# A change to a kernel

A Trainium2 kernel in raw Bass. Each change is traced through the code before it is run; then its result is given, and at the end why.

## The inputs

From the reference program:

~~~python
D_MODEL = 1024
BATCH = 1
SEQ = 512
DEPTH = 1
N_META = 16
BLOCK_Q = 128
A_HEADS = 8
A_HEAD_DIM = 64
A_WIDTH = A_HEADS * A_HEAD_DIM
IDX_HEADS = 8
IDX_DIM = 64
TOPK_MAX = 256
B_HEADS = 8
B_NOPE = 64
B_ROPE = 32
B_V = 64
B_WIDTH = B_HEADS * B_V
Q_LORA = 256
KV_LORA = 128
ROPE_THETA = 10000.0
REL_BUCKETS = 32
REL_MAX_DIST = 128
D_MIX = A_WIDTH + B_WIDTH
IN_SPLITS = (
    A_WIDTH,
    A_WIDTH,
    A_WIDTH,
    A_WIDTH,
    IDX_HEADS * IDX_DIM,
    IDX_DIM,
    IDX_HEADS,
    Q_LORA,
    KV_LORA,
    B_ROPE,
    B_WIDTH,
)
D_IN = sum(IN_SPLITS)
IN_OFFSETS = tuple(int(v) for v in np.cumsum(IN_SPLITS)[:-1])
ALPHA = (2.0 * DEPTH) ** 0.25
BETA = (8.0 * DEPTH) ** -0.25
LN_EPS = 1e-5
RMS_EPS = 1e-6
NEG = float(np.finfo(np.float32).min)
kernel_name = "hymba_dsa_mla_deepnorm"
_drawn_inputs = setup_inputs
def setup_inputs(seed: int = 0) -> dict:
    key = jax.random.key(seed)
    ks = jax.random.split(key, 16)
    f32 = jnp.float32
    nrm = lambda k, shape: jax.random.normal(k, shape, dtype=f32)
    return {
        "x": nrm(ks[0], (BATCH, SEQ, D_MODEL)),
        "meta_tokens": nrm(ks[1], (N_META, D_MODEL)),
        "ln_emb_g": 1.0 + 0.02 * nrm(ks[2], (D_MODEL,)),
        "ln_emb_b": 0.02 * nrm(ks[3], (D_MODEL,)),
        "w_in": nrm(ks[4], (DEPTH, D_MODEL, D_IN)) * D_MODEL ** -0.5,
        "w_uq": nrm(ks[5], (DEPTH, Q_LORA, B_HEADS * (B_NOPE + B_ROPE))) * Q_LORA ** -0.5,
        "q_norm_g": 1.0 + 0.02 * nrm(ks[6], (DEPTH, Q_LORA)),
        "w_ukv": nrm(ks[7], (DEPTH, KV_LORA, B_HEADS * (B_NOPE + B_V))) * KV_LORA ** -0.5,
        "kv_norm_g": 1.0 + 0.02 * nrm(ks[8], (DEPTH, KV_LORA)),
        "rel_bias": 0.2 * nrm(ks[9], (REL_BUCKETS, A_HEADS)),
        "w_out": nrm(ks[10], (DEPTH, D_MIX, D_MODEL)) * (D_MIX ** -0.5) * BETA,
        "ln_post_g": 1.0 + 0.02 * nrm(ks[11], (DEPTH, D_MODEL)),
        "ln_post_b": 0.02 * nrm(ks[12], (DEPTH, D_MODEL)),
    }
def setup_inputs(seed=0):
    import zlib
    import numpy as np
    out = dict(_drawn_inputs(seed))
    spreads = {}
    factors = {'ln_emb_g': 2.732,
     'ln_emb_b': 2.824,
     'q_norm_g': 8.0,
     'kv_norm_g': 8.0,
     'rel_bias': 8.0,
     'ln_post_g': 2.829,
     'ln_post_b': 2.887}
    for name, (base, spread) in spreads.items():
        noise = np.random.default_rng([zlib.crc32(name.encode()), seed]).standard_normal(out[name].shape)
        drawn = base * np.exp(spread * noise) if base else spread * noise
        out[name] = __import__('jax').numpy.asarray(drawn.astype(out[name].dtype))
    for name, factor in factors.items():
        out[name] = (out[name] * factor).astype(out[name].dtype)
    return out
~~~

## The kernel

This version passes the check below. Parts that the changes do not touch are left out, as marked.

~~~python
import math
from contextlib import ExitStack
import concourse.bass as bass
import concourse.mybir as mybir
import numpy as np
F32 = mybir.dt.float32
F32R = mybir.dt.float32r
BF16 = mybir.dt.bfloat16
ALU = mybir.AluOpType
ACT = mybir.ActivationFunctionType
AX_X = mybir.AxisListType.X
P = 128
D = 1024
DC = D // P
META = 16
NQ = 512
T = META + NQ
QT = NQ // P
TILES = [(4, META), (0, P), (1, P), (2, P), (3, P)]
CUT = (512, 512, 512, 320)
HEADS = 8
HD = 64
PAIRS = HEADS // 2
ROPE = 32
QL = 256
KVL = 128
TOPK = 128
PICKED = TOPK - META
ROUNDS = PICKED // 8
SWAP = [*range(16, 32), *range(16)]
BUCKETS = 32
ALPHA = 2.0 ** 0.25
LN_EPS = 1e-5
RMS_EPS = 1e-6
SCALE_A = HD ** -0.5
SCALE_B = (HD + ROPE) ** -0.5
SCALE_W = HEADS ** -0.5
MASKED = -float(2.0 ** 100)
FUTURE = -1e38
TAKEN = -3.4e38
QA, KA, VA, GA, QI, KI, WI, CQ, CKV, KPE, GB = 0, 512, 1024, 1536, 2048, 2560, 2624, 2632, 2888, 3016, 3048
CHUNKS = [(128 * j, min(128, T - 128 * j)) for j in range(5)]
NK = [META + 128 * (i + 1) for i in range(QT)]
POFF = [0, 144, 416, 816]
PW = 1344
SOFF = [800, 0, 1024, 272]
UNITS = [[3, 1, 0], [2]]
CO = [0, 512, 912, 1184, 1328]
IOFF = [896, 1024, 512, 0]
IW = 1280
VECW = 656
RING = 4
RAW = 3
BLOCKS = [("cq", 0), ("cq", 1), ("ckv", 0), ("kk", 0), ("qi", 0), ("qi", 1), ("gate", 0), ("gate", 1), ("qi", 2),
# ... lines 55 to 59 left out
EXTRA = [("out", 4), ("out", 5)]
NB = {b: n for n, b in enumerate(BLOCKS)}
UPQ = [(("uv", 0), 4), (("uqk", 2), 0), (("uqk", 2), 2), (("uqk", 2), 4)]
UPK = [(("uv", 0), 6), (("uv", 0), 7), (("uqk", 2), 6), (("uqk", 2), 7)]
SLOT, PREV = [], []
# ... lines 65 to 74 left out
LOW_BY_DVE = [b in (("out", 0), ("out", 2), ("out", 4)) for b in BLOCKS]
HIGH_BY_DVE = [b in (("cq", 0), ("cq", 1)) for b in BLOCKS]
def last_reader(b):
    kind, n = BLOCKS[b]
    return {"ckv": ("ckv", 0, 1), "kk": ("kk", 0, 1),
            "uqpe": ("qpe", 1, 0), "uv": ("kn", 1, 1), "uqk": ("kn", 3, 1), "va": ("va", n // 2, 4),
            "ka": ("ka", n, 1), "out": ("out", n, 3)}.get(kind, (kind, n, 0))
def schedule():
    order, loaded = [], [0]
    def need(block, extra=0):
        while loaded[0] < len(BLOCKS) and (loaded[0] <= NB[block] or extra):
            prev = PREV[loaded[0]]
            if (prev is not None and ("J",) + last_reader(prev) not in order
                    or BLOCKS[loaded[0]] in EXTRA and ("S", 2 * HEADS - 1) not in order):
                assert loaded[0] > NB[block], (block, BLOCKS[prev])
                break
            extra -= loaded[0] > NB[block]
            order.append(("W", loaded[0]))
            loaded[0] += 1
    def job(kind, n=0, m=0, extra=1):
        block = {"cq": ("cq", 1), "ckv": ("ckv", 0), "kk": ("kk", 0), "qpe": ("uqpe", 0), "uv": ("uv", 0),
                 "qn": UPQ[n % PAIRS][0], "kn": UPK[n % PAIRS][0], "va": ("va", 2 * n + 1)}.get(kind, (kind, n))
        need(block)
        order.append(("J", kind, n, m))
        need(block, extra)
# ... lines 100 to 105 left out
    for m in range(2):
        job("kk", 0, m)
        order.append(("RES", 2 + m))
    order.append(("SS", 0))
    job("qi", 0)
    order.append(("RES", 4))
    order.append(("SS", 1))
# ... lines 113 to 118 left out
    def pick(count):
        for _ in range(min(count, len(halves))):
            order.append(("TOPK", *halves.pop(0)))
    for h in range(HEADS):
# ... lines 123 to 126 left out
            job(*(("gate", 1), ("qi", 2), ("gate", 2), ("qi", 3), ("gate", 3), ("gate", 4), ("gate", 5))[h])
        if h == 0:
            order.append(("RES", 7))
        if h in (4, 6):
            order.append(("CAST", h // 2 - 2))
    job("qpe", 0)
    pick(2)
    job("gate", 6)
    job("qpe", 1)
    order.append(("KPE",))
    pick(3)
    job("gate", 7)
    for t in range(5):
        job("uv", 0, t)
# ... lines 141 to 146 left out
    va = [(g, t) for g in range(2) for t in range(5)][1:]
    outs = [(g, t) for g in range(4) for t in range(QT)]
    for g in range(2 * HEADS):
        p = (g % HEADS) // 2
        more = p + 1 < PAIRS
        if g < HEADS:
            jobs = [("va", *va.pop(0)) for _ in range((1, 1, 1, 1, 2, 1, 2, 0)[g])]
            if g % 2 and more:
                jobs = [("qn", p + 1)] + jobs + [("kn", p + 1, 0), ("kn", p + 1, 1)]
            if g == HEADS - 1:
# ... lines 157 to 161 left out
        values = [("PV", (g - 3) // 2)] if g >= 3 and g % 2 else []
# ... lines 163 to 171 left out
                job(*jobs.pop(0))
        order.append(("R", g))
        if g < HEADS:
            pick((1, 2, 1, 2, 2, 2, 1, 2)[g])
        if g == HEADS - 1:
            assert not halves
            order += [("MASK",), ("BIAS",)]
        for n, j in enumerate(jobs):
            if g >= HEADS and more and n == 1:
                order += values
            job(*j, extra=int(j[0] == "out"))
        if g:
            order += [("TP", g - 1), ("TQ", g - 1)]
        need(BLOCKS[0], 2)
        if HEADS + 1 <= g < HEADS + 5:
            order.append(("MIX", 4 + g - HEADS - 1))
        if g == 2 * HEADS - 2:
            order += [("MIX", 0), ("MIX", 1)]
    for _ in range(2):
        job("out", *outs.pop(0))
    order += [("TP", 2 * HEADS - 1), ("TQ", 2 * HEADS - 1), ("MIX", 2)]
    while outs:
        job("out", *outs.pop(0))
    order.append(("PV", HEADS - 1))
# ... lines 196 to 208 left out
ORDER = schedule()
JOBS = [s[1:] for s in ORDER if s[0] == "J"]
NJ = {j: n for n, j in enumerate(JOBS)}
EMPTY = {"cq": (1, 0), "ckv": (1, 0), "kk": (4, 2), "qi": (2, 2), "gate": (1, 0), "qpe": (0, 2), "uv": (1, 0),
         "qn": (1, 1), "kn": (1, 1), "va": (1, 0), "qa": (2, 2), "ka": (4, 4), "out": (0, 1)}
BY_ACT, BY_DVE = [0], [0]
for _j in JOBS:
    BY_ACT.append(BY_ACT[-1] + EMPTY[_j[0]][0])
    BY_DVE.append(BY_DVE[-1] + EMPTY[_j[0]][1])
BLOCK_OF = {"cq": lambda n, m: [("cq", 0), ("cq", 1)], "ckv": lambda n, m: [("ckv", 0)],
            "kk": lambda n, m: [("kk", 0)], "qpe": lambda n, m: [("uqpe", 0)], "uv": lambda n, m: [("uv", 0)],
            "qn": lambda n, m: [UPQ[n][0]], "kn": lambda n, m: [UPK[n][0]],
            "va": lambda n, m: [("va", 2 * n), ("va", 2 * n + 1)]}
MIXED = [s[1] for s in ORDER if s[0] == "MIX"]
LAST_JOB = [NJ[last_reader(_b)] for _b in range(len(BLOCKS))]
LAST_IN_JOB = max(n for n, j in enumerate(JOBS) if j[0] != "out")
TOPK_HALF = [(3,), (0, 1, 2)]
def build(nc, x, meta, ln_emb_g, ln_emb_b, rel_bias, ln_post_g, ln_post_b, weights, gains, onehot, cos_t,
          sin_t, out):
    vec_dram = nc.dram_tensor("bias_vector", (HEADS, VECW), F32, kind="Internal").ap()
    bias_dram = nc.dram_tensor("bias_by_distance", (HEADS, P, VECW), F32, kind="Internal").ap()
    ctx = ExitStack()
    with ctx:
        def sb(name, shape, dt=F32, into=None):
            return (into or ctx).enter_context(nc.sbuf_tensor(name, shape, dt))
        def sem(name):
            return ctx.enter_context(nc.semaphore(name))
# ... lines 236 to 241 left out
        pr = sb("pr", [P, 2, PW])
        pt = sb("pt", [P, 2, PW])
# ... lines 244 to 253 left out
        ident = sb("ident", [P, P])
# ... lines 255 to 269 left out
        qg, kvg = gain[:, 2 * DC:2 * DC + 2], gain[:, 2 * DC + 2:2 * DC + 3]
# ... lines 271 to 275 left out
            k_b = sb("k_b", [96, 2, T], into=latent)
            q_b = sb("q_b", [96, 2, NQ], into=latent)
            cqh = sb("cqh", [P, 2, NQ], F32R, latent)
            cql = sb("cql", [P, 2, NQ], F32R, latent)
            ckh = sb("ckh", [P, T], F32R, latent)
            ckl = sb("ckl", [P, T], F32R, latent)
            qpe = sb("qpe", [P, 2, NQ], into=latent)
            cos_sb = sb("cos_sb", [P, T], into=latent)
            sin_sb = sb("sin_sb", [P, T], into=latent)
# ... lines 285 to 296 left out
        cq_t, ckv_t = latent_t[:, 0:2 * NQ].rearrange("p (c n) -> p c n", c=2), latent_t[:, 2 * NQ:2 * NQ + T]
        rq, rkv = latent_t[:, 2 * NQ + T:3 * NQ + T], tmp[:, :, :].rearrange("p a n -> p (a n)")[:, 0:T]
# ... lines 299 to 304 left out
        ps_s = ctx.enter_context(nc.psum_tensor("ps_s", [P, 1536], F32))
        ps_t = ctx.enter_context(nc.psum_tensor("ps_t", [P, 1024], F32))
        ps_o = ctx.enter_context(nc.psum_tensor("ps_o", [P, 512], F32))
        ps_j = ctx.enter_context(nc.psum_tensor("ps_j", [P, 2, 512], F32))
# ... lines 309 to 311 left out
        tab_in = sem("tab_in")
# ... lines 313 to 321 left out
        w_low = sem("w_low")
# ... lines 323 to 326 left out
        res_done = sem("res_done")
        zeroed = sem("zeroed")
        stats = sem("stats")
        root = sem("root")
# ... lines 331 to 343 left out
        job_mm = sem("job_mm")
        job_act = sem("job_act")
        job_dve = sem("job_dve")
        rope_t = sem("rope_t")
        ss_mm = sem("ss_mm")
        rms_r = sem("rms_r")
        normed = sem("normed")
        low_act = sem("low_act")
        low_dve = sem("low_dve")
        wi_mm = sem("wi_mm")
        wi_cp = sem("wi_cp")
        i_mm = sem("i_mm")
# ... lines 356 to 364 left out
        t_mm = sem("t_mm")
        t_act = sem("t_act")
        t_dve = sem("t_dve")
        o_mm = sem("o_mm")
        o_mix = sem("o_mix")
# ... lines 370 to 375 left out
        kp = sem("kp")
        squared = sem("squared")
        rope_m = sem("rope_m")
        def hbank(c):
            return (ps_s[:, 512:1024], ps_o[:, :], ps_t[:, 512:1024], ps_s[:, 1024:1536])[c % 4]
        def vec_bank(n):
            return (ps_s[0:HEADS, 0:512], ps_t[0:HEADS, P:P + VECW - 512])[n]
        def mixed(low_, c):
            if c < 4:
                return (hl if low_ else hh)[:, c, 0:NQ]
            return (mbl if low_ else mbh)[:, c - 4, :]
        def cells(buf, b):
            kind = BLOCKS[b][0]
            rows = 4 if kind == "uqpe" else DC
            cols = {"kk": HD + ROPE + HEADS}.get(kind, P)
            return buf[:, 0:rows, 0:cols]
        def raw_of(b):
            return cells(raw[:, b % RAW, :, :], b)
        def ring_of(high, b):
            buf, slot = (wh if high else wl), SLOT[b]
            if slot >= RING:
                buf, slot = (wxh if high else wxl), slot - RING
            return cells(buf[:, :, slot * P:slot * P + P], b)
        def low_made(eng, b):
            eng.wait_ge(w_low, max(LOW_BY_DVE[:b + 1].count(False), 2))
            if any(LOW_BY_DVE[:b + 1]):
                eng.wait_ge(w_low_dve, LOW_BY_DVE[:b + 1].count(True))
        def slot_free(eng, b):
            if PREV[b] is not None:
                eng.wait_ge(job_mm, LAST_JOB[PREV[b]] + 1)
            if SLOT[b] >= RING:
                eng.wait_ge(s_neg, 4 * HEADS)
        def high_made(eng, b):
            if HIGH_BY_DVE[b]:
                eng.wait_ge(w_high_dve, HIGH_BY_DVE[:b + 1].count(True))
            else:
                eng.wait_ge(w_high, HIGH_BY_DVE[:b + 1].count(False))
        def low_part(eng, b, done):
            high_made(eng, b)
            slot_free(eng, b)
            eng.tensor_tensor(ring_of(False, b), raw_of(b), ring_of(True, b).bitcast(F32),
                              ALU.subtract).then_inc(done, 1)
        def high_part(act, b):
            act.wait_ge(raw_in[b % RAW], 16 * (b // RAW + 1))
            slot_free(act, b)
            act.activation(ring_of(True, b), raw_of(b), ACT.Copy).then_inc(w_high, 1)
        def q_free(act, kind, n):
            if kind == "qi" and n >= 2:
                act.wait_ge(i_mm, 3 * (2 * n - 2))
            if kind == "qa":
                act.wait_ge(i_mm, 3 * HEADS)
                if n >= 2:
                    act.wait_ge(s_mm, 2 * (HEADS + 2 * n - 2))
        def k_free(act, n):
            if n:
                act.wait_ge(s_mm, 2 * (HEADS + 2 * n))
            else:
                act.wait_ge(s_mm, 2 * HEADS)
                act.wait_ge(job_mm, NJ["kn", PAIRS - 1, 1] + 1)
                act.wait_ge(rope_t, 2)
                act.wait_ge(low_dve, 3)
                act.wait_ge(kp, 5)
                act.wait_ge(qpe_in, 32 * PAIRS)
        block = ctx.enter_context(nc.Block())
        @block.sync
        def _(sp):
# ... lines 442 to 447 left out
            for b in range(len(BLOCKS)):
# ... lines 449 to 454 left out
                if b == 3:
                    sp.wait_ge(x_t, 1)
                    sp.dma_start(emb_g, ln_emb_g.partition_broadcast(P)).then_inc(emb_in, 16)
                    sp.dma_start(emb_b, ln_emb_b.partition_broadcast(P)).then_inc(emb_in, 16)
            sp.wait_ge(t_mm, 6 * HEADS)
            sp.dma_start(post_g, ln_post_g[0].partition_broadcast(P)).then_inc(post_in, 16)
            sp.dma_start(post_b, ln_post_b[0].partition_broadcast(P)).then_inc(post_in, 16)
            for t in range(QT):
                for s, done in ((slice(CUT[t], D), y_done), (slice(0, CUT[t]), y_pool)):
# ... lines 464 to 467 left out
        def _(pool):
# ... lines 469 to 482 left out
            for stage, *arg in ORDER:
# ... lines 484 to 493 left out
                elif stage == "RES":
# ... lines 495 to 497 left out
                    if arg[0] % 2 == 0:
                        pool.tensor_tensor(res[:, t, :], res[:, t, :], emb_g, ALU.mult).then_inc(res_done, 1)
                    else:
                        pool.wait_ge(res_done, 2 * t + 1)
                        pool.tensor_tensor(res[:, t, :], res[:, t, :], emb_b, ALU.add).then_inc(res_done, 1)
                elif stage == "ZERO":
                    pool.wait_ge(res_done, 2 * QT)
                    for k in range(2):
                        for j in range(1, 5):
# ... lines 507 to 524 left out
        def _(act):
            def spread_bias(h):
                src = bass.AP(bias_dram.tensor, h * P * VECW, [[VECW - 1, P], [1, T]])
                act.dma_start(bias[:, h, :], src).then_inc(bias_in[h], 16)
# ... lines 529 to 551 left out
            for stage, *arg in ORDER:
# ... lines 553 to 555 left out
                elif stage == "J":
# ... lines 557 to 599 left out
                    elif kind == "va":
# ... lines 601 to 603 left out
                            act.wait_ge(i_add, 4)
                        act.activation(v_a[0:r, m, 256 * n:256 * n + 256], bank[0:r, 0:256],
                                       ACT.Copy).then_inc(job_act, 1)
                    elif kind == "ka":
                        k_free(act, n)
                        for e in range(2):
                            for v in range(2):
                                act.activation(ks[HD * v:HD * v + HD, e, v, 264 * m:264 * m + 264],
                                               bank[HD * e:HD * e + HD, 0:264], ACT.Copy).then_inc(job_act, 1)
                elif stage == "BIAS":
                    act.wait_ge(rep_out, 16)
                    act.wait_ge(s_mm, 2 * HEADS)
                    act.wait_ge(job_mm, NJ["kn", PAIRS - 1, 1] + 1)
                    act.wait_ge(rope_t, 2)
                    act.wait_ge(low_dve, 3)
                    act.wait_ge(kp, 5)
                    act.wait_ge(qpe_in, 32 * PAIRS)
                    spread_bias(0)
# ... lines 622 to 659 left out
                elif stage == "X":
                    g = arg[0]
                    k = g % 2
                    for n, i in enumerate(UNITS[0] + UNITS[1]):
                        act.wait_ge(s_neg, 2 * g + (1 if n < 3 else 2))
                        if n == 0 and 2 <= g <= HEADS:
                            act.wait_ge(t_mm, 3 * (g - 1))
                        if n == 0 and g >= 2:
                            act.wait_ge(r_done, 2 * (g - 1))
                        if n == 0 and g < 2:
# ... lines 670 to 677 left out
                elif stage == "TP":
                    g = arg[0]
                    k = g % 2
                    act.wait_ge(t_mm, 3 * g + 1)
                    if g >= 2:
                        act.wait_ge(o_mm, g // 2)
                    act.activation(pt[:, k, 0:512], ps_t[:, 0:512], ACT.Copy).then_inc(t_act, 1)
                elif stage == "TQ":
                    g = arg[0]
                    k = g % 2
                    act.wait_ge(t_mm, 3 * g + 3)
                    act.activation(pt[:, k, CO[2] + META:CO[2] + META + 256], ps_o[:, 0:256], ACT.Copy)
                    act.activation(pt[:, k, CO[3] + META:CO[3] + META + P], ps_o[:, 256:384],
                                   ACT.Copy).then_inc(t_act, 1)
                elif stage == "MIX":
                    c = arg[0]
                    act.wait_ge(o_mix, PAIRS + 1 + c if c < 4 else c - 3)
                    if c < 4:
                        act.wait_ge(job_mm, LAST_IN_JOB + 1)
# ... lines 697 to 709 left out
        def _(dve):
# ... lines 711 to 755 left out
            for stage, *arg in ORDER:
# ... lines 757 to 759 left out
                elif stage == "J":
# ... lines 761 to 779 left out
                    elif kind in ("qi", "qa"):
                        for e in range(2):
                            dve.wait_ge(job_act, BY_ACT[j] + e + 1)
                            dve.scalar_tensor_tensor(out=qs[HD:P, n % 2, e, :], in0=bank[HD * e:HD * e + HD, :],
                                                     scalar=SCALE_A, in1=qs[0:HD, n % 2, e, :].bitcast(F32),
                                                     op0=ALU.mult, op1=ALU.subtract).then_inc(job_dve, 1)
                    elif kind == "qpe":
                        dve.wait_ge(tab_in, 32)
                        dve.wait_ge(low_dve, 3)
                        if n:
                            dve.wait_ge(rope_t, n)
                        dve.stream_shuffle(tmp[:, 1, :], bank, SWAP).then_inc(job_dve, 1)
                        dve.tensor_tensor(tmp[:, 0, :], bank, cos_sb[:, META:T], ALU.mult).then_inc(job_dve, 1)
                        dve.wait_ge(job_dve, BY_DVE[j + 1])
# ... lines 794 to 813 left out
                    elif kind == "out":
# ... lines 815 to 820 left out
                        else:
                            dve.wait_ge(job_dve, BY_DVE[NJ["out", n - 4, m] + 1])
                            dve.tensor_tensor(y, y, bank[:, 0:256], ALU.add).then_inc(job_dve, 1)
                elif stage == "NORM" and arg[0] == 0:
                    dve.wait_ge(root, 6)
                    dve.reciprocal(rq, rq).then_inc(rms_r, 1)
                    dve.wait_ge(rms_r, 1)
                    for c in range(2):
                        dve.scalar_tensor_tensor(out=cq_t[:, c, :], in0=cq_t[:, c, :], scalar=qg[:, c:c + 1], in1=rq,
                                                 op0=ALU.mult, op1=ALU.mult).then_inc(normed, 1)
                elif stage == "NORM":
                    dve.wait_ge(root, 8)
                    dve.reciprocal(rkv, rkv).then_inc(rms_r, 1)
                    dve.wait_ge(rms_r, 2)
                    dve.scalar_tensor_tensor(out=ckv_t, in0=ckv_t, scalar=kvg[:, 0:1], in1=rkv, op0=ALU.mult,
                                             op1=ALU.mult).then_inc(normed, 1)
                elif stage == "CAST" and arg[0] == 0:
                    for c in range(2):
                        dve.wait_ge(low_act, c + 1)
                        dve.tensor_tensor(cql[:, c, :], cq_t[:, c, :], cqh[:, c, :].bitcast(F32),
                                          ALU.subtract).then_inc(low_dve, 1)
                elif stage == "CAST":
                    dve.wait_ge(low_act, 3)
                    dve.tensor_tensor(ckl[:, :], ckv_t, ckh[:, :].bitcast(F32), ALU.subtract).then_inc(low_dve, 1)
                elif stage == "KPE":
                    k0, k1 = k_b[HD:HD + ROPE, 0, :], k_b[HD:HD + ROPE, 1, :]
                    dve.wait_ge(job_act, BY_ACT[NJ["kk", 0, 1] + 1])
                    dve.wait_ge(tab_in, 32)
                    dve.stream_shuffle(k0, k1, SWAP).then_inc(kp, 1)
                    dve.wait_ge(kp, 1)
                    dve.tensor_tensor(k1, k1, cos_sb[HD:HD + ROPE, :], ALU.mult).then_inc(kp, 1)
                    dve.tensor_tensor(k0, k0, sin_sb[HD:HD + ROPE, :], ALU.mult).then_inc(kp, 1)
                    dve.wait_ge(kp, 3)
                    dve.tensor_tensor(k0, k0, k1, ALU.add).then_inc(kp, 1)
                    dve.wait_ge(kp, 4)
                    dve.tensor_copy(k1, k0).then_inc(kp, 1)
                elif stage == "I":
                    h = arg[0]
                    if h == 0:
# ... lines 860 to 893 left out
                elif stage == "S":
# ... lines 895 to 898 left out
                    if g >= 2:
                        dve.wait_ge(e_done, 4 * (g - 1))
                    if g >= HEADS:
                        dve.wait_ge(t_mm, 3 * (g - 1))
                    n = 0
                    for u, tiles in enumerate(UNITS):
                        dve.wait_ge(s_mm, 2 * g + u + 1)
# ... lines 906 to 927 left out
                elif stage == "TP":
# ... lines 929 to 931 left out
                        dve.wait_ge(zeroed, 8)
                    if g >= 2:
                        dve.wait_ge(o_mm, g // 2)
                    dve.wait_ge(t_mm, 3 * g + 2)
                    dve.tensor_copy(pt[:, k, CO[1] + META:CO[1] + META + 384], ps_t[:, 512:896])
                    sm = ps_t[0:META, 896:1024].rearrange("p (i c) -> p i c", i=QT)[:, :, META:2 * META]
                    for i in range(QT):
# ... lines 939 to 977 left out
        def _(pe):
# ... lines 979 to 991 left out
            def spread(c):
                for t in range(QT):
                    last = pe.transpose(hbank(c)[:, t * P:(t + 1) * P], res[:, t, c * P:(c + 1) * P], ident[:, :])
                last.then_inc(x_t, 1)
# ... lines 996 to 999 left out
            def passes(dst, weights, states, rows, flip=False, ready=None, part=(True, True)):
                (wa, wb), (ha, hb) = weights, states
                n, count = 0, 3 * len(rows)
                for r in rows:
                    if ready:
                        ready(r)
                    for w, h in ((wa, ha), (wa, hb), (wb, ha)):
                        a, b = (h(r), w(r)) if flip else (w(r), h(r))
                        last = pe.matmul(dst, a, b, start=n == 0 and part[0], stop=n == count - 1 and part[1])
                        n += 1
                return last
            def both(high, low_, f):
                return (lambda r: f(high, r)), (lambda r: f(low_, r))
            def output_part(n, m, start, end):
                high, low_, s = wh, wl, SLOT[NB["out", n]] * P
                if s >= RING * P:
                    high, low_, s = wxh, wxl, s - RING * P
                base = 4 if n < 4 else 0
                def ready(i):
                    pe.wait_ge(mix_h, MIXED.index(base + i) + 1)
                    pe.wait_ge(mix_l, MIXED.index(base + i) + 1)
                dst = ps_j[:, NJ["out", n, m] % 2, 0:256].rearrange("p (a n) -> p a n", a=2)
                return passes(dst, both(high, low_, lambda x, i: x[:, 2 * i:2 * i + 2, s:s + P]),
                              both(False, True, lambda x, i: mixed(x, base + i)[:, m * P:m * P + P]), range(start, end),
                              flip=True, ready=ready if n in (0, 4, 5) and m == 0 else None, part=(start == 0, end == 4))
            for stage, *arg in ORDER:
# ... lines 1026 to 1033 left out
                elif stage == "J":
                    kind, n, m = arg
                    j = NJ[kind, n, m]
                    bank = ps_j[:, j % 2, :]
                    b = max(NB[x] for x in BLOCK_OF.get(kind, lambda n, m, k=kind: [(k, n)])(n, m))
                    first = min(NB[x] for x in BLOCK_OF.get(kind, lambda n, m, k=kind: [(k, n)])(n, m))
                    if kind == "cq":
                        if n == 0:
# ... lines 1042 to 1089 left out
                    elif kind in ("qpe", "qn"):
                        if kind == "qpe" and n == 0:
                            pe.wait_ge(low_act, 2)
                            pe.wait_ge(low_dve, 2)
                        row = 2 * n if kind == "qpe" else UPQ[n][1]
                        last = passes(bank, both(wh, wl, lambda x, c: x[:, row + c, s:s + P]),
                                      both(cqh, cql, lambda x, c: x[:, c, :]), range(2))
# ... lines 1097 to 1099 left out
                    elif kind == "uv":
                        t0, r = CHUNKS[m]
                        if m == 0:
                            pe.wait_ge(low_act, 3)
                            pe.wait_ge(low_dve, 3)
                        last = passes(bank[0:r, :].rearrange("p (a n) -> p a n", a=4),
                                      both(wh, wl, lambda x, c: x[:, 0:4, s:s + P]),
                                      both(ckh, ckl, lambda x, c: x[:, t0:t0 + r]), range(1), flip=True)
# ... lines 1108 to 1190 left out
                elif stage == "TP":
                    g = arg[0]
                    src = pr[:, g % 2, :]
                    pe.wait_ge(scaled, 4 * g + 4)
                    if g:
                        pe.wait_ge(t_act, 2 * g)
                    for i in range(QT):
                        last = pe.transpose(ps_t[:, i * P:(i + 1) * P], src[:, POFF[i]:POFF[i] + P], ident[:, :])
                    last.then_inc(t_mm, 1)
                    if g:
                        pe.wait_ge(t_dve, g)
# ... lines 1202 to 1204 left out
                    for i in range(QT):
                        a = POFF[i] + P * (i + 1)
                        last = pe.transpose(ps_t[0:META, 896 + 32 * i:928 + 32 * i], src[96:P, a:a + META],
                                            ident[96:P, 96:P])
                    last.then_inc(t_mm, 1)
                elif stage == "TQ":
                    g = arg[0]
                    src = pr[:, g % 2, :]
                    if g == 0:
                        pe.wait_ge(wi_cp, 1)
                    elif g % 2 == 0:
                        pe.wait_ge(o_mix, g // 2)
                    for n, (i, j) in enumerate([(2, 2), (3, 2), (3, 3)]):
                        a = POFF[i] + P * j
                        last = pe.transpose(ps_o[:, n * P:(n + 1) * P], src[:, a:a + P], ident[:, :])
                    last.then_inc(t_mm, 1)
                elif stage == "PV":
                    n = arg[0]
                    v = v_b if n < PAIRS else v_a
# ... lines 1224 to 1226 left out
                    else:
                        pe.wait_ge(o_mix, n)
                    if n == PAIRS:
                        pe.wait_ge(job_act, BY_ACT[NJ["va", 1, 4] + 1])
                    pe.wait_ge(t_act, 4 * n + 4)
                    pe.wait_ge(t_dve, 2 * n + 2)
                    for j, (t0, r) in enumerate(CHUNKS):
                        q0 = max(0, P * j - META)
# ... lines 1235 to 1245 left out
    for b, (kind, n) in enumerate(BLOCKS):
# ... lines 1247 to 1250 left out
        elif kind in ("uqpe", "uv", "uqk"):
# ... lines 1252 to 1269 left out
def tables():
    half = BUCKETS // 2
    k = np.arange(VECW)
    dist = np.maximum(np.where(k <= T, NK[-1] - P - k, NK[-1] - P + VECW - k), 0)
    far = half + (np.log(np.maximum(dist, 1).astype(np.float32) / np.float32(half))
                  / np.float32(math.log(128 / half)) * np.float32(BUCKETS - half)).astype(np.int32)
    bucket = np.where(dist < half, dist, np.minimum(far, BUCKETS - 1))
    onehot = (np.arange(BUCKETS)[:, None] == bucket[None, :]).astype(np.float32)
    freq = np.float32(10000.0) ** (-np.arange(0, ROPE, 2, dtype=np.float32) / np.float32(ROPE))
    ang = np.arange(T, dtype=np.float32)[None, :] * freq.astype(np.float32)[:, None]
    cos, sin = np.cos(ang), np.sin(ang)
    return onehot, np.tile(np.concatenate([cos, cos]), (4, 1)), np.tile(np.concatenate([-sin, sin]), (4, 1))
NAMES = ["x", "meta_tokens", "ln_emb_g", "ln_emb_b", "rel_bias", "ln_post_g", "ln_post_b"]
def kernel(**inputs):
# ... lines 1284 to 1293 left out
    args = [nc.dram_tensor(n, a.shape, mybir.dt.from_np(a.dtype), kind="ExternalInput").ap()
            for n, a in arrays.items()]
    out = nc.dram_tensor("out", (1, NQ, D), F32, kind="ExternalOutput").ap()
# ... lines 1297 to 1300 left out
~~~

## The check

Each version is built for the chip and then run in the instruction-level simulator with its race detector on. The run must end, and the outputs must be finite and agree with the reference within bounds. A version can fail by a data race, a semaphore race, a deadlock, NaN or inf, wrong values, a read of memory that it has not written, or a refusal by the build. The simulator fills memory that was never written with NaN and refuses most reads of bytes that still belong to an earlier tile.

## Change 1, to the kernel above

~~~diff
--- before.py
+++ after.py
@@ -106,6 +106,7 @@
     for m in range(2):
         job("kk", 0, m)
         order.append(("RES", 2 + m))
+    order.append(("SWAP",))
     order.append(("SS", 0))
     job("qi", 0)
     order.append(("RES", 4))
@@ -127,14 +128,17 @@
             job(*(("gate", 1), ("qi", 2), ("gate", 2), ("qi", 3), ("gate", 3), ("gate", 4), ("gate", 5))[h])
         if h == 0:
             order.append(("RES", 7))
-        if h in (4, 6):
-            order.append(("CAST", h // 2 - 2))
+        if h == 1:
+            order.append(("KPE",))
+        if h in (3, 5):
+            order.append(("SCALE", h // 2 - 1))
+        if h in (5, 6):
+            order.append(("CAST", h - 5))
     job("qpe", 0)
-    pick(2)
+    pick(1)
     job("gate", 6)
     job("qpe", 1)
-    order.append(("KPE",))
-    pick(3)
+    pick(5)
     job("gate", 7)
     for t in range(5):
         job("uv", 0, t)
@@ -150,7 +154,7 @@
         p = (g % HEADS) // 2
         more = p + 1 < PAIRS
         if g < HEADS:
-            jobs = [("va", *va.pop(0)) for _ in range((1, 1, 1, 1, 2, 1, 2, 0)[g])]
+            jobs = [("va", *va.pop(0)) for _ in range((1, 1, 2, 0, 2, 1, 2, 0)[g])]
             if g % 2 and more:
                 jobs = [("qn", p + 1)] + jobs + [("kn", p + 1, 0), ("kn", p + 1, 1)]
             if g == HEADS - 1:
@@ -172,16 +176,19 @@
                 job(*jobs.pop(0))
         order.append(("R", g))
         if g < HEADS:
-            pick((1, 2, 1, 2, 2, 2, 1, 2)[g])
+            pick(1)
         if g == HEADS - 1:
+            pick(1)
             assert not halves
             order += [("MASK",), ("BIAS",)]
-        for n, j in enumerate(jobs):
-            if g >= HEADS and more and n == 1:
-                order += values
+        for j in jobs:
             job(*j, extra=int(j[0] == "out"))
+        if g < HEADS and g % 2:
+            pick(1)
         if g:
-            order += [("TP", g - 1), ("TQ", g - 1)]
+            order += [("TP", g - 1), ("J", "tq", g - 1, 0)]
+        if g >= HEADS and more:
+            order += values
         need(BLOCKS[0], 2)
         if HEADS + 1 <= g < HEADS + 5:
             order.append(("MIX", 4 + g - HEADS - 1))
@@ -189,7 +196,7 @@
             order += [("MIX", 0), ("MIX", 1)]
     for _ in range(2):
         job("out", *outs.pop(0))
-    order += [("TP", 2 * HEADS - 1), ("TQ", 2 * HEADS - 1), ("MIX", 2)]
+    order += [("TP", 2 * HEADS - 1), ("J", "tq", 2 * HEADS - 1, 0), ("MIX", 2)]
     while outs:
         job("out", *outs.pop(0))
     order.append(("PV", HEADS - 1))
@@ -210,7 +217,7 @@
 JOBS = [s[1:] for s in ORDER if s[0] == "J"]
 NJ = {j: n for n, j in enumerate(JOBS)}
 EMPTY = {"cq": (1, 0), "ckv": (1, 0), "kk": (4, 2), "qi": (2, 2), "gate": (1, 0), "qpe": (0, 2), "uv": (1, 0),
-         "qn": (1, 1), "kn": (1, 1), "va": (1, 0), "qa": (2, 2), "ka": (4, 4), "out": (0, 1)}
+         "qn": (1, 1), "kn": (1, 1), "va": (1, 0), "qa": (2, 2), "ka": (4, 4), "out": (0, 1), "tq": (2, 0)}
 BY_ACT, BY_DVE = [0], [0]
 for _j in JOBS:
     BY_ACT.append(BY_ACT[-1] + EMPTY[_j[0]][0])
@@ -221,7 +228,7 @@
             "va": lambda n, m: [("va", 2 * n), ("va", 2 * n + 1)]}
 MIXED = [s[1] for s in ORDER if s[0] == "MIX"]
 LAST_JOB = [NJ[last_reader(_b)] for _b in range(len(BLOCKS))]
-LAST_IN_JOB = max(n for n, j in enumerate(JOBS) if j[0] != "out")
+LAST_IN_JOB = max(n for n, j in enumerate(JOBS) if j[0] not in ("out", "tq"))
 TOPK_HALF = [(3,), (0, 1, 2)]
 def build(nc, x, meta, ln_emb_g, ln_emb_b, rel_bias, ln_post_g, ln_post_b, weights, gains, onehot, cos_t,
           sin_t, out):
@@ -349,7 +356,8 @@
         rms_r = sem("rms_r")
         normed = sem("normed")
         low_act = sem("low_act")
-        low_dve = sem("low_dve")
+        low_pool = sem("low_pool")
+        scale = sem("scale")
         wi_mm = sem("wi_mm")
         wi_cp = sem("wi_cp")
         i_mm = sem("i_mm")
@@ -433,7 +441,7 @@
                 act.wait_ge(s_mm, 2 * HEADS)
                 act.wait_ge(job_mm, NJ["kn", PAIRS - 1, 1] + 1)
                 act.wait_ge(rope_t, 2)
-                act.wait_ge(low_dve, 3)
+                act.wait_ge(low_pool, 3)
                 act.wait_ge(kp, 5)
                 act.wait_ge(qpe_in, 32 * PAIRS)
         block = ctx.enter_context(nc.Block())
@@ -456,7 +464,7 @@
                     sp.wait_ge(x_t, 1)
                     sp.dma_start(emb_g, ln_emb_g.partition_broadcast(P)).then_inc(emb_in, 16)
                     sp.dma_start(emb_b, ln_emb_b.partition_broadcast(P)).then_inc(emb_in, 16)
-            sp.wait_ge(t_mm, 6 * HEADS)
+            sp.wait_ge(job_mm, NJ["tq", 2 * HEADS - 1, 0] + 1)
             sp.dma_start(post_g, ln_post_g[0].partition_broadcast(P)).then_inc(post_in, 16)
             sp.dma_start(post_b, ln_post_b[0].partition_broadcast(P)).then_inc(post_in, 16)
             for t in range(QT):
@@ -500,6 +508,35 @@
                     else:
                         pool.wait_ge(res_done, 2 * t + 1)
                         pool.tensor_tensor(res[:, t, :], res[:, t, :], emb_b, ALU.add).then_inc(res_done, 1)
+                elif stage == "KPE":
+                    k0, k1 = k_b[HD:HD + ROPE, 0, :], k_b[HD:HD + ROPE, 1, :]
+                    pool.wait_ge(kp, 1)
+                    pool.wait_ge(tab_in, 32)
+                    pool.tensor_tensor(k1, k1, cos_sb[HD:HD + ROPE, :], ALU.mult).then_inc(kp, 1)
+                    pool.tensor_tensor(k0, k0, sin_sb[HD:HD + ROPE, :], ALU.mult).then_inc(kp, 1)
+                    pool.wait_ge(kp, 3)
+                    pool.tensor_tensor(k0, k0, k1, ALU.add).then_inc(kp, 1)
+                    pool.wait_ge(kp, 4)
+                    pool.tensor_copy(k1, k0).then_inc(kp, 1)
+                elif stage == "SCALE" and arg[0] == 0:
+                    pool.wait_ge(rms_r, 1)
+                    for c in range(2):
+                        pool.tensor_scalar(cq_t[:, c, :], cq_t[:, c, :], qg[:, c:c + 1], 1.0, ALU.mult, ALU.mult).then_inc(scale, 1)
+                        pool.wait_ge(scale, c + 1)
+                        pool.tensor_tensor(cq_t[:, c, :], cq_t[:, c, :], rq, ALU.mult).then_inc(normed, 1)
+                elif stage == "SCALE":
+                    pool.wait_ge(rms_r, 2)
+                    pool.tensor_scalar(ckv_t, ckv_t, kvg[:, 0:1], 1.0, ALU.mult, ALU.mult).then_inc(scale, 1)
+                    pool.wait_ge(scale, 3)
+                    pool.tensor_tensor(ckv_t, ckv_t, rkv, ALU.mult).then_inc(normed, 1)
+                elif stage == "CAST" and arg[0] == 0:
+                    for c in range(2):
+                        pool.wait_ge(low_act, c + 1)
+                        pool.tensor_tensor(cql[:, c, :], cq_t[:, c, :], cqh[:, c, :].bitcast(F32),
+                                           ALU.subtract).then_inc(low_pool, 1)
+                elif stage == "CAST":
+                    pool.wait_ge(low_act, 3)
+                    pool.tensor_tensor(ckl[:, :], ckv_t, ckh[:, :].bitcast(F32), ALU.subtract).then_inc(low_pool, 1)
                 elif stage == "ZERO":
                     pool.wait_ge(res_done, 2 * QT)
                     for k in range(2):
@@ -604,6 +641,12 @@
                             act.wait_ge(i_add, 4)
                         act.activation(v_a[0:r, m, 256 * n:256 * n + 256], bank[0:r, 0:256],
                                        ACT.Copy).then_inc(job_act, 1)
+                    elif kind == "tq":
+                        k = n % 2
+                        act.activation(pt[:, k, CO[2] + META:CO[2] + META + 256], bank[:, 0:256],
+                                       ACT.Copy).then_inc(job_act, 1)
+                        act.activation(pt[:, k, CO[3] + META:CO[3] + META + P], bank[:, 256:384],
+                                       ACT.Copy).then_inc(job_act, 1)
                     elif kind == "ka":
                         k_free(act, n)
                         for e in range(2):
@@ -615,7 +658,7 @@
                     act.wait_ge(s_mm, 2 * HEADS)
                     act.wait_ge(job_mm, NJ["kn", PAIRS - 1, 1] + 1)
                     act.wait_ge(rope_t, 2)
-                    act.wait_ge(low_dve, 3)
+                    act.wait_ge(low_pool, 3)
                     act.wait_ge(kp, 5)
                     act.wait_ge(qpe_in, 32 * PAIRS)
                     spread_bias(0)
@@ -663,7 +706,7 @@
                     for n, i in enumerate(UNITS[0] + UNITS[1]):
                         act.wait_ge(s_neg, 2 * g + (1 if n < 3 else 2))
                         if n == 0 and 2 <= g <= HEADS:
-                            act.wait_ge(t_mm, 3 * (g - 1))
+                            act.wait_ge(job_mm, NJ["tq", g - 2, 0] + 1)
                         if n == 0 and g >= 2:
                             act.wait_ge(r_done, 2 * (g - 1))
                         if n == 0 and g < 2:
@@ -678,17 +721,10 @@
                 elif stage == "TP":
                     g = arg[0]
                     k = g % 2
-                    act.wait_ge(t_mm, 3 * g + 1)
+                    act.wait_ge(t_mm, 2 * g + 1)
                     if g >= 2:
                         act.wait_ge(o_mm, g // 2)
                     act.activation(pt[:, k, 0:512], ps_t[:, 0:512], ACT.Copy).then_inc(t_act, 1)
-                elif stage == "TQ":
-                    g = arg[0]
-                    k = g % 2
-                    act.wait_ge(t_mm, 3 * g + 3)
-                    act.activation(pt[:, k, CO[2] + META:CO[2] + META + 256], ps_o[:, 0:256], ACT.Copy)
-                    act.activation(pt[:, k, CO[3] + META:CO[3] + META + P], ps_o[:, 256:384],
-                                   ACT.Copy).then_inc(t_act, 1)
                 elif stage == "MIX":
                     c = arg[0]
                     act.wait_ge(o_mix, PAIRS + 1 + c if c < 4 else c - 3)
@@ -785,7 +821,7 @@
                                                      op0=ALU.mult, op1=ALU.subtract).then_inc(job_dve, 1)
                     elif kind == "qpe":
                         dve.wait_ge(tab_in, 32)
-                        dve.wait_ge(low_dve, 3)
+                        dve.wait_ge(normed, 3)
                         if n:
                             dve.wait_ge(rope_t, n)
                         dve.stream_shuffle(tmp[:, 1, :], bank, SWAP).then_inc(job_dve, 1)
@@ -821,39 +857,13 @@
                         else:
                             dve.wait_ge(job_dve, BY_DVE[NJ["out", n - 4, m] + 1])
                             dve.tensor_tensor(y, y, bank[:, 0:256], ALU.add).then_inc(job_dve, 1)
-                elif stage == "NORM" and arg[0] == 0:
-                    dve.wait_ge(root, 6)
-                    dve.reciprocal(rq, rq).then_inc(rms_r, 1)
-                    dve.wait_ge(rms_r, 1)
-                    for c in range(2):
-                        dve.scalar_tensor_tensor(out=cq_t[:, c, :], in0=cq_t[:, c, :], scalar=qg[:, c:c + 1], in1=rq,
-                                                 op0=ALU.mult, op1=ALU.mult).then_inc(normed, 1)
+                elif stage == "SWAP":
+                    dve.wait_ge(job_act, BY_ACT[NJ["kk", 0, 1] + 1])
+                    dve.stream_shuffle(k_b[HD:HD + ROPE, 0, :], k_b[HD:HD + ROPE, 1, :], SWAP).then_inc(kp, 1)
                 elif stage == "NORM":
-                    dve.wait_ge(root, 8)
-                    dve.reciprocal(rkv, rkv).then_inc(rms_r, 1)
-                    dve.wait_ge(rms_r, 2)
-                    dve.scalar_tensor_tensor(out=ckv_t, in0=ckv_t, scalar=kvg[:, 0:1], in1=rkv, op0=ALU.mult,
-                                             op1=ALU.mult).then_inc(normed, 1)
-                elif stage == "CAST" and arg[0] == 0:
-                    for c in range(2):
-                        dve.wait_ge(low_act, c + 1)
-                        dve.tensor_tensor(cql[:, c, :], cq_t[:, c, :], cqh[:, c, :].bitcast(F32),
-                                          ALU.subtract).then_inc(low_dve, 1)
-                elif stage == "CAST":
-                    dve.wait_ge(low_act, 3)
-                    dve.tensor_tensor(ckl[:, :], ckv_t, ckh[:, :].bitcast(F32), ALU.subtract).then_inc(low_dve, 1)
-                elif stage == "KPE":
-                    k0, k1 = k_b[HD:HD + ROPE, 0, :], k_b[HD:HD + ROPE, 1, :]
-                    dve.wait_ge(job_act, BY_ACT[NJ["kk", 0, 1] + 1])
-                    dve.wait_ge(tab_in, 32)
-                    dve.stream_shuffle(k0, k1, SWAP).then_inc(kp, 1)
-                    dve.wait_ge(kp, 1)
-                    dve.tensor_tensor(k1, k1, cos_sb[HD:HD + ROPE, :], ALU.mult).then_inc(kp, 1)
-                    dve.tensor_tensor(k0, k0, sin_sb[HD:HD + ROPE, :], ALU.mult).then_inc(kp, 1)
-                    dve.wait_ge(kp, 3)
-                    dve.tensor_tensor(k0, k0, k1, ALU.add).then_inc(kp, 1)
-                    dve.wait_ge(kp, 4)
-                    dve.tensor_copy(k1, k0).then_inc(kp, 1)
+                    n = arg[0]
+                    dve.wait_ge(root, (6, 8)[n])
+                    dve.reciprocal((rq, rkv)[n], (rq, rkv)[n]).then_inc(rms_r, 1)
                 elif stage == "I":
                     h = arg[0]
                     if h == 0:
@@ -899,7 +909,7 @@
                     if g >= 2:
                         dve.wait_ge(e_done, 4 * (g - 1))
                     if g >= HEADS:
-                        dve.wait_ge(t_mm, 3 * (g - 1))
+                        dve.wait_ge(job_mm, NJ["tq", g - 2, 0] + 1)
                     n = 0
                     for u, tiles in enumerate(UNITS):
                         dve.wait_ge(s_mm, 2 * g + u + 1)
@@ -932,7 +942,7 @@
                         dve.wait_ge(zeroed, 8)
                     if g >= 2:
                         dve.wait_ge(o_mm, g // 2)
-                    dve.wait_ge(t_mm, 3 * g + 2)
+                    dve.wait_ge(t_mm, 2 * g + 2)
                     dve.tensor_copy(pt[:, k, CO[1] + META:CO[1] + META + 384], ps_t[:, 512:896])
                     sm = ps_t[0:META, 896:1024].rearrange("p (i c) -> p i c", i=QT)[:, :, META:2 * META]
                     for i in range(QT):
@@ -1035,6 +1045,14 @@
                     kind, n, m = arg
                     j = NJ[kind, n, m]
                     bank = ps_j[:, j % 2, :]
+                    if kind == "tq":
+                        pe.wait_ge(job_act, BY_ACT[j - 1])
+                        pe.wait_ge(job_dve, BY_DVE[j - 1])
+                        for i, (t, c) in enumerate([(2, 2), (3, 2), (3, 3)]):
+                            a = POFF[t] + P * c
+                            last = pe.transpose(bank[:, i * P:(i + 1) * P], pr[:, n % 2, a:a + P], ident[:, :])
+                        last.then_inc(job_mm, 1)
+                        continue
                     b = max(NB[x] for x in BLOCK_OF.get(kind, lambda n, m, k=kind: [(k, n)])(n, m))
                     first = min(NB[x] for x in BLOCK_OF.get(kind, lambda n, m, k=kind: [(k, n)])(n, m))
                     if kind == "cq":
@@ -1090,7 +1108,7 @@
                     elif kind in ("qpe", "qn"):
                         if kind == "qpe" and n == 0:
                             pe.wait_ge(low_act, 2)
-                            pe.wait_ge(low_dve, 2)
+                            pe.wait_ge(low_pool, 2)
                         row = 2 * n if kind == "qpe" else UPQ[n][1]
                         last = passes(bank, both(wh, wl, lambda x, c: x[:, row + c, s:s + P]),
                                       both(cqh, cql, lambda x, c: x[:, c, :]), range(2))
@@ -1101,7 +1119,7 @@
                         t0, r = CHUNKS[m]
                         if m == 0:
                             pe.wait_ge(low_act, 3)
-                            pe.wait_ge(low_dve, 3)
+                            pe.wait_ge(low_pool, 3)
                         last = passes(bank[0:r, :].rearrange("p (a n) -> p a n", a=4),
                                       both(wh, wl, lambda x, c: x[:, 0:4, s:s + P]),
                                       both(ckh, ckl, lambda x, c: x[:, t0:t0 + r]), range(1), flip=True)
@@ -1193,7 +1211,7 @@
                     src = pr[:, g % 2, :]
                     pe.wait_ge(scaled, 4 * g + 4)
                     if g:
-                        pe.wait_ge(t_act, 2 * g)
+                        pe.wait_ge(t_act, g)
                     for i in range(QT):
                         last = pe.transpose(ps_t[:, i * P:(i + 1) * P], src[:, POFF[i]:POFF[i] + P], ident[:, :])
                     last.then_inc(t_mm, 1)
@@ -1207,17 +1225,6 @@
                         last = pe.transpose(ps_t[0:META, 896 + 32 * i:928 + 32 * i], src[96:P, a:a + META],
                                             ident[96:P, 96:P])
                     last.then_inc(t_mm, 1)
-                elif stage == "TQ":
-                    g = arg[0]
-                    src = pr[:, g % 2, :]
-                    if g == 0:
-                        pe.wait_ge(wi_cp, 1)
-                    elif g % 2 == 0:
-                        pe.wait_ge(o_mix, g // 2)
-                    for n, (i, j) in enumerate([(2, 2), (3, 2), (3, 3)]):
-                        a = POFF[i] + P * j
-                        last = pe.transpose(ps_o[:, n * P:(n + 1) * P], src[:, a:a + P], ident[:, :])
-                    last.then_inc(t_mm, 1)
                 elif stage == "PV":
                     n = arg[0]
                     v = v_b if n < PAIRS else v_a
@@ -1228,7 +1235,8 @@
                         pe.wait_ge(o_mix, n)
                     if n == PAIRS:
                         pe.wait_ge(job_act, BY_ACT[NJ["va", 1, 4] + 1])
-                    pe.wait_ge(t_act, 4 * n + 4)
+                    pe.wait_ge(t_act, 2 * n + 2)
+                    pe.wait_ge(job_act, BY_ACT[NJ["tq", 2 * n + 1, 0] + 1])
                     pe.wait_ge(t_dve, 2 * n + 2)
                     for j, (t0, r) in enumerate(CHUNKS):
                         q0 = max(0, P * j - META)
~~~

### Trace

1. The hunks, in order.
- Schedule: `SWAP` after the `kk` jobs; `KPE` at h=1, `SCALE` at h=3,5, `CAST` at h=5,6; `pick` and `va` counts changed; `TQ` becomes job `("J","tq",g-1,0)`; `values` (PV) placed after it.
- `EMPTY["tq"] = (2, 0)`; `LAST_IN_JOB` skips `tq`.
- Semaphores: `low_dve` becomes `low_pool`; `scale` is new.
- `k_free`, `BIAS`, PE `qpe`/`uv`: wait on `low_pool`.
- SP, ACT `X`, DVE `S`: `t_mm` waits become `job_mm` waits on a `tq` job.
- Pool: takes `KPE`, `SCALE`, `CAST` (`k_b`, `cq_t`, `ckv_t`, `cql`, `ckl`).
- ACT: `tq` copies from `ps_j` into `pt`; `TP` waits `2g+1`; `TQ` removed.
- DVE: `qpe` waits `normed` 3; `SWAP`; `NORM` keeps only the reciprocal; `TP` waits `2g+2`.
- PE: `tq` transposes into `ps_j`; `TP` waits `t_act` g; `TQ` removed; `PV` waits recounted.

2. Schedule counts. Old picks: 2+3+(1+2+1+2+2+2+1+2=13)=18. New: 1+5+8+1 (g=7) +4 (odd g)=19, the last after `assert not halves`, so 18 precede it. The assertion holds if the left-out picks are unchanged; the 19th is cut to zero by `min(count, len(halves))`. `va`: 1+1+2+0+2+1+2+0=9, as before.

3. `t_mm`, `t_act`. PE `TP` now gives two increments per g: 2g+1 after the first four transposes, 2g+2 after the meta ones. ACT waits 2g+1 (g=0: 1; g=15: 31), DVE 2g+2 (2; 32). `t_act` gets one per g, so `pe.wait_ge(t_act, g)` covers copy g-1, and PV n waits 2n+2: `TP` 2n and 2n+1 (n=7: 16, the total). These agree.

4. The `tq` job and its bank. PE waits `BY_ACT[j - 1]` and `BY_DVE[j - 1]`, the sums over jobs 0..j-2, so job j-2's readers of bank `j % 2` are finished. `pr[:, n % 2]` is ready because PE passed `scaled >= 4g+4` in `TP` g just before. The output is 384 fp32 columns, inside one bank. ACT gives two `job_act` increments, matching `(2, 0)`. ACT's wait on `job_mm` before the `kind` branches lies in lines left out. The write into `pt[:, k]` follows ACT `TP`'s `o_mm >= g // 2` on the same sequencer, as the old `TQ` did. PV n waits `BY_ACT[NJ["tq", 2n+1, 0] + 1]`, both copies of both heads.

5. Reuse of `pr`. `X` g and `S` g wait for `tq` g-2 on `job_mm`; that job is ordered in trip g-1, before them. For g=2 it is `tq` 0; for g=15 it is `tq` 13. MATMULs complete in program order on TensorE, so the `TP` reads are covered too. No cycle forms.

6. Removed PE `TQ` waits: `wi_cp` 1 and `o_mix` g//2 guarded `ps_o`. `tq` no longer writes `ps_o`. PV's own guard for n=0 is in lines 1224 to 1226, left out; for the `else` branch `o_mix >= n` remains.

7. Bank parity of `out`. Inserting `tq` jobs shifts `NJ["out", n, m] % 2`; `output_part` and the evacuation both derive the bank from `NJ`. Whether an `out` group is split around a `tq` job depends on left-out lines 196 to 208 and the PE `out` branch.

8. `SWAP` and Pool `KPE`. DVE `SWAP` waits for ACT's `kk` copies and gives `kp` 1; Pool waits `kp >= 1` and `tab_in >= 32`, gives 2 and 3, waits 3, gives 4, waits 4, gives 5. `kp >= 3` needs the shuffle and both multiplies: no other set of increments reaches it. `EMPTY["kk"]` has two DVE increments per job, which precede `SWAP` on DVE; their targets are left out. All operands are SBUF, partitions 64 to 95. `k_free` and `BIAS` still wait `kp` 5.

9. `SCALE`. Trip c=0: `tensor_scalar` gives `scale` 1, wait 1, multiply by `rq`, `normed` 1; c=1: `scale` 2, `normed` 2; second stage: `scale` 3, `normed` 3. `rms_r` 1 and 2 come from DVE `NORM`, behind `root` 6 and 8, the same gate the old in-place scaling used. Product order changes from one fused instruction to two; both compute (x·g)·r in fp32. The `NORM` positions and ACT's cast stage on `normed`/`low_act` are left out. Does ACT wait `normed` at a point ahead of work that Pool needs? `SCALE` waits only on DVE `NORM` and itself, and Pool's earlier `KPE` waits only on `SWAP` and a DMA, so a cycle would need ACT's cast ahead of its own `root` increments, which the old order also forbids. One risk stays: Pool's `W` stages between them wait on ACT's `w_high` and on `job_mm`; if ACT's cast stands before such a `W` and `SCALE` after it, ACT and Pool wait on each other. Its position is not printed.

10. Pool `CAST`. It waits `low_act` c+1, which follows ACT's read of `cq_t`, which follows `normed`; that orders Pool's own `SCALE` write before this read. The output is `float32r` from Pool; the printed `low_part` writes the low weights by the same subtract, and which engine calls it is left out. The Trainium skill does not say whether GpSimd may write `float32r`. `CAST` 0 at h=5 comes after `SCALE` 1 on Pool and PE `qpe` waits `low_pool` 2.

11. DVE `qpe` and `tmp`. `rkv` is a view of `tmp`, columns 0..527, so it spans `tmp[:, 0, :]` and the start of `tmp[:, 1, :]`. Its last reader is now Pool's multiply, which gives `normed` 3; DVE waits `normed >= 3` before writing `tmp`. Its own reciprocal write precedes that multiply through `rms_r` 2. The dropped `low_dve >= 3` also ordered DVE `qpe` after the reads of `ckv_t` by ACT's cast and by `CAST` 1. The printed `qpe` lines write only `tmp`; the writes in lines 794 to 813 are left out, and `qpe` is a tensor of its own. Other DVE stages between `NORM` and `SCALE` (such as `I`) formerly followed the `rkv`/`rq` reads in DVE order; whether they write `tmp` or `latent_t` is not printed.

12. Readers of `k_b` rope rows. Formerly DVE `KPE` stood before DVE's `kn` work, so a wait on `job_dve` could cover it; now Pool writes those rows. PE's first score matmul needs `kp` 5 or a chain through Pool. `pe.wait_ge(low_pool, 2)` at `qpe` 0 is such a chain in issue order: Pool's `tensor_copy(k1, k0)` is earlier on its queue, but the Trainium skill ("GPSIMD Engine Reference") warns that consecutive Pool instructions are no barrier between cores; it also states strict FIFO per Q7 core in "TensorE: Matmul & The Clock Gate", and `CAST` spans all eight cores, so its completion follows the copy. PE's explicit `kp` wait, if any, is left out.

13. Forecast. No printed line yields a certain fault: counts for `t_mm`, `t_act`, `scale`, `normed`, `kp` and `job_act` agree at first, middle and last trips. The riskiest new access is DVE `qpe` overwriting `tmp` while Pool reads `rkv`, closed by `dve.wait_ge(normed, 3)`; next is `tq` writing `ps_j`, closed by the `BY_ACT[j - 1]` and `BY_DVE[j - 1]` waits. Remaining possibilities, a race through lost DVE order (steps 11, 12) or a Pool–ACT cycle (step 9), rest on unseen lines. The version is expected to pass.

Verdict before the run: it passes the check (chance of passing: 57 in 100).

### Result

The version failed with a data race.

~~~text
RaceCondition: Serialization hazard (Pool instruction with Q7 core 4 reading SBUF partitions 64-79 then Pool instruction with Q7 core 0 reading SBUF partitions 64-79): the earlier instruction is Pool instruction #36 and engine Pool is only synchronized with Pool instructions through #33 when the current instruction issues; two Q7 cores both reading, or both writing, the same 16 SBUF partitions at the same time can corrupt data and hang the Pool engine (seen on trn2 hardware). Make the Pool engine wait for the earlier instruction's completion before it issues the current one.
Earlier instruction:
I-248 :  PL TensorTensor wait:S[job_mm]>=11 out=[dt.float32r@wl_set:[[4096, 128], [512, 8], [1, 128]]] in=[dt.float32@raw_set:[[3072, 128], [1, 1024]], dt.float32@wh_set:[[4096, 128], [512, 8], [1, 128]]] op=AluOpType.subtract  update:S[w_low]++1
Current instruction:
I-251 :  PL TensorTensor wait:S[tab_in]>=32 out=[dt.float32@k_b_set+68112:[[1056, 32], [1, 528]]] in=[dt.float32@k_b_set+68112:[[1056, 32], [1, 528]], dt.float32@cos_sb_set+33792:[[528, 32], [1, 528]]] op=AluOpType.mult  update:S[kp]++1
~~~

## Trying a fix

The message pairs two Pool instructions. I-248, Pool instruction #36, is a low-weight subtract over 128 partitions, so core 4 reads partitions 64-79. I-251 is `pool.tensor_tensor(k1, k1, cos_sb[HD:HD + ROPE, :], ALU.mult)`: it starts at partition 64, so core 0 takes them. Pool is known finished only through #33. `kp` 1 comes from DVE and `tab_in` from a DMA; neither orders #36. Moving `KPE` to Pool set this off.

A repair can drain earlier full-width work: `w_low` for every `W` ordered before `KPE` (likely issued there by Pool), and `res_done` 8 for `RES`. The mirror slip follows the last `tensor_copy`: nothing printed makes the next Pool instruction wait for `kp` 5. Waiting inside `KPE` covers both edges; `SCALE` and `CAST` start at partition 0.

~~~diff
--- before.py
+++ after.py
@@ -511,4 +511,6 @@
                 elif stage == "KPE":
                     k0, k1 = k_b[HD:HD + ROPE, 0, :], k_b[HD:HD + ROPE, 1, :]
+                    low_made(pool, max(s[1] for s in ORDER[:ORDER.index(("KPE",))] if s[0] == "W"))
+                    pool.wait_ge(res_done, 2 * QT)
                     pool.wait_ge(kp, 1)
                     pool.wait_ge(tab_in, 32)
@@ -519,4 +521,5 @@
                     pool.wait_ge(kp, 4)
                     pool.tensor_copy(k1, k0).then_inc(kp, 1)
+                    pool.wait_ge(kp, 5)
                 elif stage == "SCALE" and arg[0] == 0:
                     pool.wait_ge(rms_r, 1)
~~~

The `w_low` and `res_done` waits finish the subtracts and `RES` work before core 0 touches partitions 64-79, and `kp` 5 finishes the copy before core 4 returns. `RES` 7 precedes `KPE`, so 8 is reachable. The `w_low` count rests on left-out lines; a low part issued later than its `W` would deadlock. Another unprinted Pool stage before `KPE`, or a hidden race from the lost DVE order, could still fail. A pass is likelier than not. Chance of passing: 66 in 100.

The patched version passed the check.

The run confirms that the added waits remove the reported hazard and that their targets are reached; the patched version was not run on a chip. It cures the fault and keeps `KPE` on Pool, giving up the overlap of `KPE` with the Pool work on either side. The `w_low` wait assumes left-out lines that issue the low parts. The `res_done` wait and the trailing `kp` 5 were not tested alone.

## Why change 1 failed

The rule comes from the message: two Q7 cores must not both read, or both write, the same 16 partitions at once, even where no bytes are shared. Before the change these lines ran on DVE, which has no Q7 cores.

The Trainium skill ("GPSIMD Engine Reference") confirms that consecutive Pool instructions are no barrier between cores. On trn2 such a meeting has been seen to corrupt data and hang the engine, as the message says; whether it happens depends on timing.

The trace in hindsight. Step 8 went wrong by what it left out. It counted `kp` correctly, then rightly said "All operands are SBUF, partitions 64 to 95", as if a legal operand and ordered data sufficed. It never looked at the Pool instructions before `KPE`, though the printed `RES` work takes all partitions of `res`. Step 9 had itself noted that `KPE` "waits only on `SWAP` and a DMA", and that Pool has `W` stages.

Step 12 cited the warning about cores but applied it only to readers of `k_b`. It used the full-width `CAST` after the copy as an ordering chain and missed the mirrored hazard between the copy and the next full-width instruction, which the printed lines leave open and which the run did not report. Step 13 carried the gap into the forecast: its remaining possibilities, a race through lost DVE order or a Pool–ACT cycle, leave out one Pool instruction against another.

Step 10's open question is answered by I-248: Pool already writes a `float32r` output there. The possible faults of steps 9 and 11 did not appear in the patched version, which edits only the `KPE` stage.

To carry over. When work on a partition slice moves onto Pool, compare its start partition with those of the Pool instructions before and after it. Where two that start at different partitions both read, or both write, the same 16 partitions through different Q7 cores, the earlier one must be known complete before Pool issues the later one, even where no bytes are shared.
